# A change to a kernel

A Trainium2 kernel in raw Bass for eight cores. Each change is traced through the code before it is run; then its result is given, and at the end why.

## The inputs

From the reference program:

~~~python
D_MODEL = 1024
BATCH = 8
SEQ = 4096
DEPTH = 4
DEC_BATCH = 32
DEC_SEQ = 32
PAST_LEN = 4096
CHUNK = 64
N_MIXERS = 3
EXPAND = 2
D_INNER = EXPAND * D_MODEL
POOL_WINDOWS = (2, 4, 8, 16)
N_POOL_GROUPS = len(POOL_WINDOWS)
POOL_GROUP = D_INNER // N_POOL_GROUPS
POOL_HIST = max(POOL_WINDOWS) - 1
CONV_WIDTH = 31
CONV_HIST = CONV_WIDTH - 1
SGU_CHUNK = 128
SGU_HEADS = 4
SGU_HEAD_DIM = D_INNER // SGU_HEADS
RMS_EPS = 1e-6
LN_EPS = 1e-5
N_POOL = (DEPTH + 2) // 3
N_CONV = (DEPTH + 1) // 3
N_SGU = DEPTH // 3
kernel_name = 'hybrid_pool_conv_sgu_streaming_step'
def setup_inputs(seed: int = 0) -> dict:
    key = jax.random.key(seed)
    ks = jax.random.split(key, 24)
    nrm = jax.random.normal
    f32 = jnp.float32
    D, E = D_MODEL, D_INNER
    return {
        'x_prompt': nrm(ks[0], (BATCH, SEQ, D), f32),
        'x_sample': nrm(ks[1], (DEC_BATCH, DEC_SEQ, D), f32),
        'state_pool': nrm(ks[2], (N_POOL, DEC_BATCH, POOL_HIST, E), f32),
        'state_conv': 0.5 * nrm(ks[3], (N_CONV, DEC_BATCH, CONV_HIST, E), f32),
        'norm_g': 1.0 + 0.02 * nrm(ks[4], (DEPTH, D), f32),
        'pool_in_w': nrm(ks[5], (N_POOL, D, 2 * E), f32) * D ** -0.5,
        'pool_w': nrm(ks[6], (N_POOL, N_POOL_GROUPS, POOL_GROUP, POOL_GROUP), f32) * POOL_GROUP ** -0.5,
        'pool_scale': 1.0 + 0.02 * nrm(ks[7], (N_POOL, E), f32),
        'pool_out_w': nrm(ks[8], (N_POOL, E, D), f32) * E ** -0.5,
        'conv_in_w': nrm(ks[9], (N_CONV, D, 3 * E), f32) * D ** -0.5,
        'conv_w': nrm(ks[10], (N_CONV, CONV_WIDTH, E), f32) * CONV_WIDTH ** -0.5,
        'conv_b': 0.02 * nrm(ks[11], (N_CONV, E), f32),
        'conv_norm_g': 1.0 + 0.02 * nrm(ks[12], (N_CONV, E), f32),
        'conv_norm_b': 0.02 * nrm(ks[13], (N_CONV, E), f32),
        'conv_out_w': nrm(ks[14], (N_CONV, E, D), f32) * E ** -0.5,
        'sgu_in_w': nrm(ks[15], (N_SGU, D, 3 * E), f32) * D ** -0.5,
        'sgu_norm_g': 1.0 + 0.02 * nrm(ks[16], (N_SGU, E), f32),
        'sgu_norm_b': 0.02 * nrm(ks[17], (N_SGU, E), f32),
        'sgu_w': nrm(ks[18], (N_SGU, SGU_HEADS, SGU_CHUNK, SGU_CHUNK), f32) * SGU_CHUNK ** -0.5,
        'sgu_b': 1.0 + 0.02 * nrm(ks[19], (N_SGU, SGU_HEADS, SGU_CHUNK), f32),
        'sgu_out_w': nrm(ks[20], (N_SGU, E, D), f32) * E ** -0.5,
        'final_g': 1.0 + 0.02 * nrm(ks[21], (D,), f32),
    }
~~~

## The kernel

This version passes the check below. Parts that the changes do not touch are left out, as marked.

~~~python
import numpy as np
from contextlib import ExitStack
import concourse.bass as bass
import concourse.mybir as mybir
from concourse.bass_utils import run_bass_kernel_spmd
F32 = mybir.dt.float32
BF16 = mybir.dt.bfloat16
ALU = mybir.AluOpType
AF = mybir.ActivationFunctionType
D = 1024
E = 2048
SEQ = 4096
NCORE = 8
NSAMP = 4
SLEN = 32
NTOK = SEQ + NSAMP * SLEN
T = 384
NG = NTOK // T
LASTG = NG - 1
NTOT = 4 * NG
PROMPT_LAST = 256
RMS_EPS = 1e-6
LN_EPS = 1e-5
POOL_WINDOWS = (2, 4, 8, 16)
CPAD = 31
# ... lines 26 to 28 left out
SEQN = 31 + T
SEGS = 31 + SLEN
SEQS0 = 31 + PROMPT_LAST
SEQSW = SEQS0 + NSAMP * SEGS
NRES = 16
NRING = 5
NSEQ = 3
# ... lines 36 to 38 left out
NYM = 18
NBIG = 22
NXR = 5
NZP = 5
# ... lines 43 to 48 stand in the diff
P_CONVW = P_PSCALE + 32
P_CONVB = P_CONVW + 512
P_CONVNG = P_CONVB + 16
P_CONVNB = P_CONVNG + 16
P_SGG = P_CONVNB + 16
P_SGB = P_SGG + 16
NPAR = P_SGB + 16
B_RATIO = 0
B_IDENT = B_RATIO + 64
NBC = B_IDENT + 32
# ... lines 59 to 68 left out
        for gq in range(4):
# ... lines 70 to 84 left out
CHUNKS = chunk_names()
CHUNK = {name: i for i, name in enumerate(CHUNKS)}
NCH = len(CHUNKS)
STAGED = [c for gq in range(4) for c in (("wg", 0, gq), ("wt", 0, gq, 0), ("wt", 0, gq, 1))]
STAGED += [("pz", 0, c) for c in range(8)]
CASTS = [("po", 0, m) for m in range(8)]
# ... lines 91 to 96 left out
CASTNO = {name: i for i, name in enumerate(CASTS)}
def layer(n):
    return n // NG
def group(n):
    return n % NG
def resident_slot(name):
    kind = name[0]
    if kind == "pv":
        j, c = name[1], name[2]
        return (c % 2) * 8 + ((0, 1, 2, 3), (2, 6, 3, 7))[j][c // 2]
    if kind == "pz":
        j, c = name[1], name[2]
        return (c % 2) * 8 + ((4, 5, 6, 7), (0, 4, 1, 5))[j][c // 2]
    if kind == "ca":
        return resident_slot(("pv", 0, name[1]))
    if kind == "cg":
        return resident_slot(("pz", 0, name[1]))
    if kind in ("sv", "su"):
        c = name[1]
        half, pr = c % 2, c // 2 + (4 if kind == "su" else 0)
        return resident_slot(("cg" if half else "ca", pr))
    raise KeyError(name)
RESIDENT = [
    [("pv", 0, c) for c in range(8)] + [("pz", 0, c) for c in range(8)],
    [("ca", c) for c in range(8)] + [("cg", c) for c in range(8)],
    [("sv", c) for c in range(8)] + [("su", c) for c in range(8)],
    [("pv", 1, c) for c in range(8)] + [("pz", 1, c) for c in range(8)],
]
def resident_before(l, name):
    return next(c for c in RESIDENT[l - 1] if resident_slot(c) == resident_slot(name))
def stages():
    def norm(n, part):
        if n >= NTOT:
            return
        if part == "sq":
            yield ("sq", n, 0)
            yield ("sq", n, 1)
# ... lines 134 to 144 stand in the diff
            yield ("out", n, m)
            if m > 0:
                yield ("store", n, m - 1)
    def start():
# ... lines 149 to 158 left out
        yield from norm(0, "sq")
        yield ("fold", 0, 1)
# ... lines 161 to 167 stand in the diff
        yield from norm(0, 0)
        yield from norm(0, 1)
# ... lines 170 to 181 left out
    def cast(n, i):
        for k in casts.get((layer(n), group(n), i), []):
            yield ("cast", n, k)
    def pool(n):
# ... lines 186 to 222 stand in the diff
        m, ct = (n, s - lag) if s >= lag else (n - 1, s + 16 - lag)
        if layer(m) == 1:
# ... lines 225 to 242 left out
    def conv(n):
        g = group(n)
        for s in range(16):
# ... lines 246 to 252 left out
            yield from normed(n - 1, s)
# ... lines 254 to 259 stand in the diff
                if s in (1, 2):
                    yield from outs(n - 1, range(4 * s - 4, 4 * s))
                if s == 3:
                    yield ("store", n - 1, 7)
            else:
                if s == 13:
                    yield ("res", n - 1, 0)
                if s == 15:
                    yield from outs(n - 1, (0, 1))
                if s < 3 and g > 1:
# ... lines 270 to 285 stand in the diff
            if s == 4:
# ... lines 287 to 311 left out
        for ct in range(16):
# ... lines 313 to 316 left out
    def sgu(n):
# ... lines 318 to 330 left out
        yield from outs(n - 1, (2, 3))
        yield ("ss", n, 1)
# ... lines 333 to 344 stand in the diff
                yield ("affine", n, 2 * ct)
                yield ("affine", n, 2 * ct + 1)
            yield from cast(n, ct)
            if ct == 3:
# ... lines 349 to 356 stand in the diff
                yield ("fold", 1, FOLDSTEP[ct])
# ... lines 358 to 366 left out
    for n in range(3 * NG, 4 * NG):
# ... lines 368 to 375 stand in the diff
    yield ("y", n, 1)
# ... lines 377 to 390 left out
    for what, n, i in stages():
# ... lines 392 to 404 left out
    def dma(self, name, *key):
        self.count[name] = self.count.get(name, 0) + 16
        self.table[key] = self.count[name]
        return 16
    def at(self, *key):
        return self.known[key] if self.known else 1
# ... lines 411 to 416 left out
    def wait_ge(self, sem, value):
        if self.seen.get(id(sem), 0) < value:
            self.seen[id(sem)] = value
            self.engine.wait_ge(sem, value)
# ... lines 421 to 429 left out
        before = self.holder.get(bank)
# ... lines 431 to 433 left out
    if key[0] in ("v", "z", "gl", "vq", "vhist", "us", "ms", "fin", "mean", "var"):
        return True
    return key[0] == "ss" and key[-1] == 3
def build_once(known):
    nc = bass.Bass("TRN2", target_bir_lowering=False)
    C = Marks(known)
# ... lines 440 to 448 left out
    stconv = dram("stconv", [16, 128, NSAMP * CPAD], F32, "ExternalInput")
# ... lines 450 to 453 left out
    wq = dram("wq", [NCH, 128, 2048], BF16, "Internal")
# ... lines 455 to 457 left out
    def sb(name, shape, dt):
        return es.enter_context(nc.sbuf_tensor(name, shape, dt))
    def semaphore(name):
        return es.enter_context(nc.semaphore(name))
    ps = es.enter_context(nc.psum_tensor("ps", [128, 4096], F32))
    slots = sb("slots", [128, NRES + NRING, 2048], BF16)
    pairs = slots[:, 0:NRES, :].rearrange("p (two e) c -> p two e c", two=2)
    xin = sb("xin", [128, 8, T], F32)
# ... lines 466 to 468 left out
    rs = sb("rs", [128, T], F32)
    par = sb("par", [128, NPAR], F32)
    bc = sb("bc", [128, NBC], F32)
    wm = sb("wm", [128, 2, 4, 128], BF16)
    ones_d = sb("ones_d", [128, 128], BF16)
# ... lines 474 to 480 stand in the diff
    def rf(off, n):
        assert off % 4 == 0 and off // 4 + n <= RW, (off, n, RW)
        return R[:, off // 4:off // 4 + n]
# ... lines 484 to 490 left out
    rsl = rf(o_free, T)
# ... lines 492 to 497 left out
    agb = [rb(o_agb + q * 2 * AGW, AGW) for q in range(NAGB)]
# ... lines 499 to 508 stand in the diff
    bst = [rf(o_bst + i * 128, 24) for i in range(2)]
    mv = [rf(o_bst + 256 + i * 32, 5) for i in range(2)]
# ... lines 511 to 515 left out
    seq = [rf(i * 1664, SEQN) for i in range(NSEQ)]
    seqS = [rf(4992 + i * 2176, SEQSW) for i in range(2)]
    s_buf = [rf(9344 + i * 2176, SEQSW) for i in range(2)]
    d_buf = [rf(13696 + i * 1536, T) for i in range(2)]
# ... lines 520 to 522 left out
    vh = rf(25408, 240).rearrange("p (c r) -> p c r", c=16)
    rsf = rf(26368, T)
# ... lines 525 to 530 stand in the diff
    act_done = semaphore("act_done")
    dve_done = semaphore("dve_done")
    pool_done = semaphore("pool_done")
    const_in = [semaphore("const_in%d" % i) for i in range(4)]
    stage_in = [semaphore("stage_in%d" % i) for i in range(NSTAGE)]
    ring_in = [semaphore("ring_in%d" % i) for i in range(NRING)]
    resident_in = [semaphore("resident_in%d" % i) for i in range(NRES)]
    x_in = [semaphore("x_in%d" % i) for i in range(2)]
    xr_in = [semaphore("xr_in%d" % i) for i in range(NXR)]
    x_out = [semaphore("x_out%d" % i) for i in range(NXR)]
    xr8_in = semaphore("xr8_in")
    y_out = semaphore("y_out")
# ... lines 543 to 549 stand in the diff
    bias_in = semaphore("bias_in")
    affine_in = semaphore("affine_in")
    vn_out = [semaphore("vn_out%d" % i) for i in range(2)]
    cast_done = [semaphore("cast_done%d" % i) for i in range(NCAST)]
# ... lines 554 to 556 left out
    def ymt(n, ct):
        if layer(n) in (0, 3):
            return ym2[:, ct, :] if n % 2 else ym[:, ct, :]
        return ym[:, (NRES * n + ct) % NYM, :]
    def bigt(n, ct):
        return big[(16 * n + ct) % NBIG]
    def bank(b, n, c0=0, p0=0, p1=128):
        return ps[p0:p1, b * 512 + c0:b * 512 + c0 + n]
# ... lines 565 to 572 left out
    def x_source(l):
        return xT if l == 0 else xs[l - 1]
    def xr_slot(n, m):
        return (8 * n + m) % NXR
# ... lines 577 to 580 left out
    def _(e):
        pe = Waiter(e)
        B = Banks()
        def claim(key, b=None):
# ... lines 585 to 594 left out
            inst.then_inc(tile_full, C.up("tile_full", "full", *key))
# ... lines 596 to 620 left out
            C.note(("used", name), C.count["tile_full"])
        pe.wait_ge(pool_done, C.at("consts"))
        for what, n, i in stages():
# ... lines 624 to 747 left out
                    C.note(("used", ("sv", 2 * q)), C.count["tile_full"])
                    C.note(("used", ("sv", 2 * q + 1)), C.count["tile_full"])
# ... lines 750 to 756 left out
            elif what == "ss":
                v = 1 if (group(n) == LASTG and i == 2) else 0
                for hd in range(4):
                    key = (what, n, i, hd)
                    b = claim(key)
                    pe.wait_ge(act_done, C.at("vn", n, i))
                    for m in range(4):
                        inst = e.matmul(bank(b, 128, 128 * m),
# ... lines 765 to 770 stand in the diff
        if layer(n) in (0, 3):
            if n == 1:
                eng.wait_ge(act_done, C.at("converted", len(STAGED) - 1))
# ... lines 774 to 790 left out
        before = 16 * n + ct - NZP
# ... lines 792 to 800 left out
    def _(e):
        act = Waiter(e)
        def done(inst, *key):
            inst.then_inc(act_done, C.up("act_done", *key))
        fed = 12
        def load_ring(upto):
            nonlocal fed
            while fed < min(upto, len(ring_order)):
                name = ring_order[fed]
                k = CASTNO[name]
                act.wait_ge(cast_done[k % NCAST], C.at("cast", k))
                act.wait_ge(tile_full, C.at("ring_used", fed - NRING))
                s = fed % NRING
# ... lines 814 to 819 stand in the diff
            key = (what, n, i)
# ... lines 821 to 834 left out
                     "free", "vhist", n, i)
            elif what == "sq":
                if n == 0:
                    act.wait_ge(const_in[0], 16)
                act.wait_ge(x_in[i], C.at("x_in", n, i))
                if n >= 2:
                    act.wait_ge(tile_full, C.at("h_last", n - 2))
                    if layer(n - 2) == 3:
                        act.wait_ge(tile_full, C.at("full", "fin", n - 2))
                for k in range(4 * i, 4 * i + 4):
                    done(e.activation(out=hk(n, k), in_=xin[:, k, :], func=AF.Square), "sq", n, k)
            elif what == "sqs":
                act.wait_ge(x_in[i // 2], C.at("x_in", n, i // 2))
                if i > 0:
                    act.wait_ge(tile_full, C.at("full", "ms_step", n, i - 1))
                elif n > NG + 1:
                    act.wait_ge(tile_full, C.at("full", "ms_step", n - 1, 3))
                for k in (2 * i, 2 * i + 1):
                    done(e.activation(out=sqs[k % 2], in_=xin[:, k, :], func=AF.Square), "sq", n, k)
            elif what == "root":
# ... lines 855 to 862 stand in the diff
                q = 16 * n + i
                if g != LASTG:
# ... lines 865 to 904 left out
            elif what == "us":
                act.wait_ge(tile_full, C.at("full", *key))
                act.wait_ge(pad_out, 16)
                b = bank_of(*key)
# ... lines 909 to 923 stand in the diff
                    act.wait_ge(tile_full, C.at("full", "mean_step", n, i - 2))
# ... lines 925 to 936 left out
            elif what == "rstd":
# ... lines 938 to 944 stand in the diff
                                  scale=par[:, P_CONVNG + i:P_CONVNG + i + 1]), "swish", n, i)
            elif what == "vs":
# ... lines 947 to 951 left out
                for q in range(4):
                    act.wait_ge(tile_full, C.at("full", "vq", n, i, q))
                    if i >= 2 or n > 2 * NG:
                        before = 3 * n + i - 2
                        act.wait_ge(act_done, C.at("vn", before // 3, before % 3))
# ... lines 957 to 959 left out
# ... lines 960 to 967 stand in the diff
# ... lines 968 to 975 left out
            elif what == "ss":
# ... lines 977 to 983 left out
                for m in range(4):
                    c = 12 + m
                    inst = e.activation(out=spat[:, c, 128 * i:128 * i + 128], in_=bank(b, 128, 128 * m), func=AF.Copy,
                                        scale=par[:, P_SGG + c:P_SGG + c + 1])
                done(inst, "free", *key)
            for r in range(len(ring_chunks(what, n, i))):
                if ring_place[(what, n, i, r)] >= 12:
# ... lines 991 to 996 stand in the diff
        def done(inst, *key):
            inst.then_inc(dve_done, C.up("dve_done", *key))
        for what, n, i in stages():
# ... lines 1000 to 1005 stand in the diff
# ... lines 1006 to 1009 left out
            elif what == "fold":
                slot = resident_slot(("pv", n, 2 * i))
                for dt in range(8):
                    key = ("fold", n, i, dt)
                    dve.wait_ge(tile_full, C.at("full", *key))
                    if n == 1 and dt == 0:
                        for c in (2 * i, 2 * i + 1):
                            dve.wait_ge(tile_full, C.at("used", resident_before(3, ("pv", 1, c))))
# ... lines 1018 to 1068 stand in the diff
                if l == 3:
                    dve.wait_ge(xr8_in, C.at("xr8_in", n))
                    dst = xr8[:, i, :]
                else:
                    s = xr_slot(n, i)
# ... lines 1074 to 1084 stand in the diff
                                                op0=ALU.mult, op1=ALU.mult), "y", n, k)
            elif what == "a":
                dve.wait_ge(tile_full, C.at("full", *key))
                dve.wait_ge(act_done, C.at("free", "gl", n, i))
# ... lines 1089 to 1096 left out
                else:
                    e.scalar_tensor_tensor(out=agb[q][:, 0:PROMPT_LAST], in0=t[:, 0:PROMPT_LAST], scalar=1.0,
                                           in1=bank(b, PROMPT_LAST), op0=ALU.add, op1=ALU.mult)
                    e.scalar_tensor_tensor(out=by_sample(agb[q][:, PROMPT_LAST:AGW], CPAD, SLEN),
# ... lines 1101 to 1109 stand in the diff
                    c32 = cso[i % 2].rearrange("p (s f) -> p s f", f=30)
# ... lines 1111 to 1119 left out
            elif what == "taps":
# ... lines 1121 to 1126 left out
                b, pc = bank_of(*key), P_CONVB + i
                np_ = T if g != LASTG else PROMPT_LAST
# ... lines 1129 to 1134 left out
                done(inst, "free", *key)
# ... lines 1136 to 1146 stand in the diff
                t = (3 * n + i) % 2
                before = 3 * n + i - 2
                for q in range(4):
                    dve.wait_ge(act_done, C.at("free", "vq", n, i, q))
                    done(e.bn_stats(out=bst[t][:, 6 * q:6 * q + 6], in_=vraw[t][:, 512 * q:512 * q + 512]), "bst", n, i, q)
                dve.wait_ge(dve_done, C.at("bst", n, i, 3))
                if before >= 6 * NG:
                    dve.wait_ge(act_done, C.at("vn", before // 3, before % 3))
# ... lines 1155 to 1163 stand in the diff
                dve.wait_ge(tile_full, C.at("full", "bias", n))
# ... lines 1165 to 1198 left out
                done(e.tensor_tensor(out=zf, in0=bank(bank_of(*key), T), in1=zf, op=ALU.mult), "free", *key)
# ... lines 1200 to 1208 left out
    def _(e):
        pool = Waiter(e)
        def done(inst, *key):
            inst.then_inc(pool_done, C.up("pool_done", *key))
# ... lines 1213 to 1218 left out
        for what, n, i in stages():
# ... lines 1220 to 1262 left out
            elif what == "su":
# ... lines 1264 to 1266 left out
                done(e.tensor_tensor(out=ymt(n, i), in0=spat[:, i, :], in1=gate_factor(n, i), op=ALU.mult), "ym", n, i)
# ... lines 1268 to 1274 stand in the diff
                    pool.wait_ge(cast_done[i % NCAST], C.at("cast", i - NCAST))
                e.dma_start(out=wq[c], in_=wst[c]).then_inc(cast_done[i % NCAST],
                                                            C.dma(("cast_done", i % NCAST), "cast", i))
# ... lines 1278 to 1294 stand in the diff
            if before >= 0:
                sp.wait_ge(x_out[s], C.at("x_out", before // 8, before % 8))
            else:
                sp.wait_ge(dve_done, C.at("wm"))
            e.dma_start(out=xr[:, s, :], in_=x_source(layer(n))[m, :, columns(n)]).then_inc(
                xr_in[s], C.dma(("xr_in", s), "xr_in", n, m))
        for what, n, i in stages():
            l, g = layer(n), group(n)
            if what == "staged":
                if i >= NSTAGE:
                    sp.wait_ge(act_done, C.at("converted", i - NSTAGE))
# ... lines 1306 to 1320 stand in the diff
            elif what == "wm":
                e.dma_start(out=sgw32, in_=sgwT).then_inc(const_in[2], 16)
                e.dma_start(out=mask, in_=bcin[:, B_MASK:B_MASK + 128]).then_inc(const_in[3], 16)
                sp.wait_ge(pool_done, C.at("consts"))
# ... lines 1325 to 1341 left out
            elif what == "store":
                if l < 3:
                    s = xr_slot(n, i)
                    sp.wait_ge(dve_done, C.at("free", "out", n, i))
                    e.dma_start(out=xs[l][i, :, columns(n)], in_=xr[:, s, :]).then_inc(
                        x_out[s], C.dma(("x_out", s), "x_out", n, i))
            elif what == "y" and i == 1:
# ... lines 1349 to 1376 stand in the diff
                e.dma_start(out=asc[i, :, CPAD + g * T:CPAD + g * T + w], in_=agb[q][:, 0:w]).then_inc(
# ... lines 1378 to 1434 left out
        kind, at = name[0], name[1:]
# ... lines 1436 to 1445 left out
        elif kind in ("ca", "cg", "cz"):
# ... lines 1447 to 1449 left out
        elif kind in ("su", "sv", "sz"):
# ... lines 1451 to 1457 left out
_PROG = {}
# ... lines 1459 to 1464 left out
    par = np.zeros((128, NPAR), np.float32)
# ... lines 1466 to 1484 left out
    for gq, w in enumerate(POOL_WINDOWS):
# ... lines 1486 to 1497 left out
        smp = x_sample[NSAMP * c:NSAMP * (c + 1)].reshape(NSAMP * SLEN, D)
        xt[:, :, SEQ:] = smp.T.reshape(8, 128, NSAMP * SLEN)
        sp = state_pool[:, NSAMP * c:NSAMP * (c + 1)]
        sp = sp.transpose(0, 3, 1, 2).reshape(2, 16, 128, NSAMP * 15).transpose(0, 2, 1, 3).reshape(2, 128, 960)
        sc = state_conv[0, NSAMP * c:NSAMP * (c + 1)]
        stc = np.zeros((16, 128, NSAMP, CPAD), np.float32)
# ... lines 1504 to 1508 left out
    res = run_bass_kernel_spmd(_PROG["p"], in_maps, core_ids=list(range(NCORE)))
# ... lines 1510 to 1534 left out
~~~

## The check

Each version is built for the chip and then run in the instruction-level simulator with its race detector on. The run must end, and the outputs must be finite and agree with the reference within bounds. A version can fail by a data race, a semaphore race, a deadlock, NaN or inf, wrong values, a read of memory that it has not written, or a refusal by the build. The simulator fills memory that was never written with NaN and refuses most reads of bytes that still belong to an earlier tile. The race detector takes semaphore waits and drains, with what follows from them, as order. Queue order serves between TensorE's matmuls and transposes, except in the row-tile case below; on another engine it does not order a compute instruction's write after an earlier compute instruction's read, whatever the distance. It also counts as data races, when nothing orders them, two engines on one PSUM bank and 32-partition quadrant, reads included; two matmuls from different row tiles of one tiling mode into one bank and quadrant; and two Pool instructions in which different Q7 cores both read or both write the same 16 partitions, the cores being counted from each operand's start partition. A wait on an engine's compute instruction covers its earlier compute instructions. Most reads of SBUF or PSUM bytes last written under another tensor's name are refused, padding included.

## Change 1, to the kernel above

~~~diff
--- before.py
+++ after.py
@@ -43,6 +43,7 @@
 NGL = 2
 NCAST = 8
 NSTAGE = 3
+NSTC = 4
 P_NORMG = 0
 P_FINALG = P_NORMG + 32
 P_PSCALE = P_FINALG + 8
@@ -134,11 +135,9 @@
         elif part == "ms":
             yield ("ms", n, 0)
             yield ("root", n, 0)
-        elif part == "rs":
-            yield ("rs", n, 0)
         else:
             yield ("h", n, part)
-            if part == 1 and 0 < n < NTOT - 1:
+            if part == 1 and 0 < n < NTOT - 1 and layer(n - 1) != 1:
                 yield ("xin", n + 1, 0)
     def outs(n, ms):
         for m in ms:
@@ -161,7 +160,6 @@
         for k in (8, 9, 10):
             yield ("staged", 0, k)
         yield from norm(0, "ms")
-        yield from norm(0, "rs")
         yield ("fold", 0, 2)
         for k in (11, 12, 13):
             yield ("staged", 0, k)
@@ -186,37 +184,46 @@
         l, g = layer(n), group(n)
         for ct in range(16):
             yield ("v", n, ct)
-            if ct == 0 and n > 0:
+            if ct == 0 and n > 0 and (l == 0 or g == 0):
                 yield ("res", n - 1, 0)
             yield ("z", n, ct)
             if n == 0 and ct < 5:
                 yield ("staged", 0, 15 + ct)
-            if n == 0 and ct == 5:
+            if n == 0 and ct == 3:
                 yield ("xin", 1, 0)
-            yield ("mix", n, ct)
+            yield ("sum", n, ct)
+            if ct > 0:
+                yield ("gate", n, ct - 1)
+            elif g > 0:
+                yield ("gate", n - 1, 15)
+            yield ("diff", n, ct)
             yield from cast(n, ct)
             if n == LASTG and ct % 2 == 1:
                 yield ("swap", n, ct // 2)
-            if 2 <= ct < 6 and n > 0:
-                yield from outs(n - 1, (2 * ct - 4, 2 * ct - 3))
-            if ct == 6 and n > 0:
+            if 2 <= ct < 10 and n > 0:
+                yield from outs(n - 1, (ct - 2,))
+            if ct == 10 and n > 0:
                 yield ("store", n - 1, 7)
-                if l == 3 and g > 0:
+            if l == 3 and g > 0:
+                if 3 <= ct < 11:
+                    yield ("fin_sq", n - 1, ct - 3)
+                if ct == 11:
                     yield ("fin_ms", n - 1, 0)
-            if ct == 7 and l == 3 and g > 0:
-                yield ("fin", n - 1, 0)
-            if ct in (8, 9) and l == 3 and g > 0:
-                yield ("y", n - 1, ct - 8)
-            if ct == 8:
+                    yield ("fin", n - 1, 0)
+                if ct in (12, 13):
+                    yield ("y", n - 1, ct - 12)
+            if l == 3 and ct == 15 and g < LASTG:
+                yield ("res", n, 0)
+            if ct == 11:
                 yield from norm(n + 1, "sq")
-            if ct == 10:
+            if ct == 12:
                 yield from norm(n + 1, "ms")
-            if ct == 11:
-                yield from norm(n + 1, "rs")
-            if ct in (12, 13):
-                yield from norm(n + 1, ct - 12)
+            if ct in (13, 14):
+                yield from norm(n + 1, ct - 13)
             if g == LASTG and ct % 2 == 1:
                 yield ("us", n, ct // 2)
+        if g == LASTG:
+            yield ("gate", n, 15)
     ZSTEP = {9: (0, 3), 10: (3, 6), 11: (6, 9), 12: (9, 12), 13: (12, 16)}
     CENTRE = {4: (0, 2), 5: (2, 7), 6: (7, 12), 7: (12, 16)}
     def behind(what, n, s, lag):
@@ -254,6 +261,16 @@
             yield from cast(n, s)
             if g == LASTG and s % 2 == 1:
                 yield ("swap", n, s // 2)
+            if 8 <= s < 12:
+                yield ("sqs", n + 1, s - 8)
+            if 9 <= s < 13:
+                yield ("mss", n + 1, s - 9)
+            if s == 12:
+                yield ("root", n + 1, 0)
+            if s in (14, 15):
+                yield from norm(n + 1, s - 14)
+            if s == 1:
+                yield ("xin", n + 1, 0)
             if g == 0:
                 if s == 0:
                     yield ("res", n - 1, 0)
@@ -270,16 +287,6 @@
                     yield from outs(n - 2, (2 * s + 2, 2 * s + 3))
                 if s == 3 and g > 1:
                     yield ("store", n - 2, 7)
-            if 8 <= s < 12:
-                yield ("sqs", n + 1, s - 8)
-            if 9 <= s < 13:
-                yield ("mss", n + 1, s - 9)
-            if s == 12:
-                yield ("root", n + 1, 0)
-            if s == 13:
-                yield from norm(n + 1, "rs")
-            if s in (14, 15):
-                yield from norm(n + 1, s - 14)
     def conv_drain(n):
         for s in range(5):
             yield from behind("c16", n + 1, s, 5)
@@ -333,12 +340,13 @@
         yield from outs(n - 1, (4, 5))
         yield ("ss", n, 2)
         yield from outs(n - 1, (6, 7))
-        if g == LASTG:
-            for c in range(8):
-                yield ("swap", n, c)
         for ct in range(16):
             yield ("z", n, ct)
             yield ("su", n, ct)
+            if n == 2 * NG and ct == 0:
+                yield ("xin", n + 1, 0)
+            if g == LASTG and ct % 2 == 1:
+                yield ("swap", n, ct // 2)
             if ct == 0:
                 yield ("store", n - 1, 7)
             if g == LASTG and ct < 8:
@@ -349,8 +357,6 @@
                 yield from norm(n + 1, "sq")
             if ct == 6:
                 yield from norm(n + 1, "ms")
-            if ct == 7:
-                yield from norm(n + 1, "rs")
             if ct in (8, 9):
                 yield from norm(n + 1, ct - 8)
             if g == LASTG and ct in FOLDSTEP:
@@ -368,8 +374,9 @@
         yield from pool(n)
     n = 4 * NG - 1
     yield ("res", n, 0)
-    yield from outs(n, range(8))
-    yield ("store", n, 7)
+    for m in range(8):
+        yield ("out", n, m)
+        yield ("fin_sq", n, m)
     yield ("fin_ms", n, 0)
     yield ("fin", n, 0)
     yield ("y", n, 0)
@@ -474,7 +481,7 @@
     ones_e = sb("ones_e", [128, 128], BF16)
     ones_1 = sb("ones_1", [128, 128], BF16)
     epsb = sb("epsb", [128, 2], F32)
-    RW = (212863 - 12 - (NRES + NRING) * 4096 - 12288 - 12352 - NYM * 768 - NXR * 1536 - 1536
+    RW = (212863 - 12 - (NRES + NRING) * 4096 - 12288 - 12352 - NYM * 768 - NXR * 1536 - 1536 - 32
           - (NPAR + NBC) * 4 - 2048 - 768 - 8) // 128 * 32
     R = sb("scratch", [128, RW], F32)
     RB = R[:, :].bitcast(BF16)
@@ -499,10 +506,10 @@
     o_wdt = o_agb + NAGB * 2 * AGW
     wdt = [rb(o_wdt + i * 2048, 1024) for i in range(NWD)]
     o_cso = o_wdt + NWD * 2048
-    o_sqs = o_cso + 1200 + 2 * 496
+    o_sqs = o_cso + 1200 + NSTC * 496
     sqs = [rb(o_sqs + i * 768, T) for i in range(2)]
     cso = [rf(o_cso + i * 600, 150) for i in range(2)]
-    stc = [rf(o_cso + 1200 + i * 496, NSAMP * CPAD) for i in range(2)]
+    stc = [rf(o_cso + 1200 + i * 496, NSAMP * CPAD) for i in range(NSTC)]
     spat = rf(0, 16 * T).rearrange("p (c t) -> p c t", t=T)
     bt = rf(24576, 2048).rearrange("p (c t) -> p c t", t=128)
     o_bst = o_ash + 16384 + 2 * 4096
@@ -525,6 +532,7 @@
     xr8 = rf(o_ash, 8 * T).rearrange("p (c t) -> p c t", t=T)
     stage = [rf(o_ash + i * 8192, 2048) for i in range(NSTAGE)]
     sgw32 = xr[:, 0:3, :].rearrange("p a b -> p (a b)")[:, 0:1024].rearrange("p (v h i) -> p v h i", v=2, h=4)
+    psh = sb("psh", [128, 8], F32)
     mask = xr[:, 3, 0:128]
     pad_src = rb(20608, 16 * CPAD)
     tile_full = semaphore("tile_full")
@@ -543,7 +551,7 @@
     a_out = [semaphore("a_out%d" % i) for i in range(NAGB)]
     ash_in = [semaphore("ash_in%d" % i) for i in range(NASH)]
     pad_out = semaphore("pad_out")
-    stconv_in = [semaphore("stconv_in%d" % i) for i in range(2)]
+    stconv_in = [semaphore("stconv_in%d" % i) for i in range(NSTC)]
     conv_state_out = [semaphore("conv_state_out%d" % i) for i in range(2)]
     pool_state_in = semaphore("pool_state_in")
     pool_state_out = semaphore("pool_state_out")
@@ -765,6 +773,18 @@
                                         lhsT=vnb[(3 * n + i) % 2][:, (4 * hd + m) * 128:(4 * hd + m + 1) * 128],
                                         rhs=wm[:, v, hd, :], start=True, stop=True)
                     full(inst, *key)
+    def columns(n):
+        return slice(group(n) * T, group(n) * T + T)
+    def load_rows(eng, e, n):
+        if n > 0:
+            eng.wait_ge(dve_done, C.at("h", n - 1, 7))
+        if layer(n) > 0:
+            for m in range(8):
+                eng.wait_ge(x_out[xr_slot(n - NG, m)], C.at("x_out", n - NG, m))
+        for hf in range(2):
+            e.dma_start(out=xin[:, 4 * hf:4 * hf + 4, :],
+                        in_=x_source(layer(n))[4 * hf:4 * hf + 4, :, columns(n)].rearrange("k p t -> p k t")).then_inc(
+                x_in[hf], C.dma(("x_in", hf), "x_in", n, hf))
     def by_sample(ap, off, width):
         return ap.rearrange("p (s f) -> p s f", f=SEGS)[:, :, off:off + width]
     def rows_written(eng, n, ct):
@@ -814,6 +834,13 @@
                 e.dma_start(out=slots[:, ring_slot(fed), :], in_=wq[CHUNK[name]]).then_inc(
                     ring_in[s], C.dma(("ring_in", s), "ring_in", fed))
                 fed += 1
+        def load_resident(l, name):
+            k = CASTNO[name]
+            act.wait_ge(cast_done[k % NCAST], C.at("cast", k))
+            act.wait_ge(tile_full, C.at("used", resident_before(l, name)))
+            s = resident_slot(name)
+            e.dma_start(out=slots[:, s, :], in_=wq[CHUNK[name]]).then_inc(
+                resident_in[s], C.dma(("resident_in", s), "resident_in", name))
         act.wait_ge(pool_done, C.at("consts"))
         for what, n, i in stages():
             l, g = layer(n), group(n)
@@ -855,8 +882,10 @@
                 act.wait_ge(tile_full, C.at("full", "ms", n))
                 if n > 0:
                     act.wait_ge(dve_done, C.at("h", n - 1, 7))
-                done(e.activation(out=rs[:, :], in_=bank(7, T), func=AF.Sqrt, bias=epsb[:, 0:1], scale=1.0),
+                done(e.activation(out=rs[:, :], in_=bank(7, T), func=AF.Ln, bias=epsb[:, 0:1], scale=1.0),
                      "free", "ms", n)
+                act.wait_ge(act_done, C.at("free", "ms", n))
+                done(e.activation(out=rs[:, :], in_=rs[:, :], func=AF.Exp, scale=-0.5), "rs", n)
             elif what == "v":
                 act.wait_ge(tile_full, C.at("full", *key))
                 b = bank_of(*key)
@@ -909,15 +938,17 @@
                 done(e.activation(out=ust[:, 2 * i:2 * i + 2, :],
                                   in_=bank(b, 256).rearrange("p (c f) -> p c f", f=128)[:, :, 0:75], func=AF.Copy),
                      "free", *key)
-            elif what == "out" and l == 3:
-                act.wait_ge(dve_done, C.at("free", *key))
+            elif what == "fin_sq":
+                act.wait_ge(dve_done, C.at("free", "out", n, i))
                 act.wait_ge(tile_full, C.at("h_last", n))
                 done(e.activation(out=hk(n, i), in_=xr8[:, i, :], func=AF.Square), "fin_sq", n, i)
             elif what == "fin":
                 act.wait_ge(tile_full, C.at("full", "fin", n))
                 if g > 0:
                     act.wait_ge(dve_done, C.at("y", n - 1, 7))
-                done(e.activation(out=rsf, in_=bank(6, T), func=AF.Sqrt, bias=epsb[:, 0:1], scale=1.0), "free", "fin", n)
+                done(e.activation(out=rsf, in_=bank(6, T), func=AF.Ln, bias=epsb[:, 0:1], scale=1.0), "free", "fin", n)
+                act.wait_ge(act_done, C.at("free", "fin", n))
+                done(e.activation(out=rsf, in_=rsf, func=AF.Exp, scale=-0.5), "rsf", n)
             elif what == "c16":
                 act.wait_ge(dve_done, C.at("free", "taps", n, i))
                 if i >= 2:
@@ -938,7 +969,9 @@
                 act.wait_ge(tile_full, C.at("full", "var_step", n, 15))
                 if n > NG:
                     act.wait_ge(dve_done, C.at("scaled", n - 1, 15))
-                done(e.activation(out=rsl, in_=bank(7, T), func=AF.Sqrt, bias=epsb[:, 1:2], scale=1.0), "free", "var", n)
+                done(e.activation(out=rsl, in_=bank(7, T), func=AF.Ln, bias=epsb[:, 1:2], scale=1.0), "free", "var", n)
+                act.wait_ge(act_done, C.at("free", "var", n))
+                done(e.activation(out=rsl, in_=rsl, func=AF.Exp, scale=-0.5), "rsl", n)
             elif what == "swish":
                 act.wait_ge(dve_done, C.at("scaled", n, i))
                 done(e.activation(out=bigt(n, i), in_=bigt(n, i), func=AF.Silu, bias=par[:, P_CONVNB + i:P_CONVNB + i + 1],
@@ -960,8 +993,10 @@
             elif what == "vn":
                 t = (3 * n + i) % 2
                 act.wait_ge(dve_done, C.at("stats", n, i))
-                done(e.activation(out=mv[t][:, 2:3], in_=mv[t][:, 1:2], func=AF.Sqrt, bias=epsb[:, 1:2], scale=1.0),
-                     "vstd", n, i)
+                done(e.activation(out=mv[t][:, 2:3], in_=mv[t][:, 1:2], func=AF.Ln, bias=epsb[:, 1:2], scale=1.0),
+                     "vln", n, i)
+                act.wait_ge(act_done, C.at("vln", n, i))
+                done(e.activation(out=mv[t][:, 3:4], in_=mv[t][:, 2:3], func=AF.Exp, scale=-0.5), "vrstd", n, i)
                 act.wait_ge(dve_done, C.at("vnmr", n, i))
                 act.wait_ge(act_done, C.at("free", "vq", n, i, 3))
                 if i >= 2 or n > 2 * NG:
@@ -991,6 +1026,18 @@
                     load_ring(ring_place[(what, n, i, r)] + NRING)
             if what == "z" and (n, i) in FIRST_RING:
                 load_ring(13 + FIRST_RING.index((n, i)))
+            if what == "swap":
+                if l == 0:
+                    load_resident(1, ("ca", i))
+                    load_resident(1, ("cg", i))
+                elif l == 1:
+                    for name in RESIDENT[2]:
+                        if resident_before(2, name) in (("ca", i), ("cg", i)):
+                            load_resident(2, name)
+                else:
+                    load_resident(3, ("pz", 1, i))
+            elif what == "xin" and n > NG and layer(n - 2) == 1:
+                load_rows(act, e, n)
     @blk.vector
     def _(e):
         dve = Waiter(e)
@@ -1000,6 +1047,12 @@
             l, g = layer(n), group(n)
             key = (what, n, i)
             if what == "wm":
+                dve.wait_ge(const_in[0], 16)
+                for j in range(2):
+                    inst = e.tensor_scalar(out=psh[:, 4 * j:4 * j + 4], in0=par[:, P_PSCALE + 16 * j:P_PSCALE + 16 * j + 4],
+                                           scalar1=0.5, scalar2=None, op0=ALU.mult)
+                done(inst, "psh")
+                dve.wait_ge(dve_done, C.at("psh"))
                 dve.wait_ge(const_in[1], 16)
                 dve.wait_ge(const_in[2], 16)
                 dve.wait_ge(const_in[3], 16)
@@ -1018,51 +1071,64 @@
                     done(e.tensor_copy(out=pairs[:, :, slot, dt * 256:dt * 256 + 256],
                                        in_=bank(bank_of(*key), 512).rearrange("p (two c) -> p two c", two=2)),
                          "free", *key)
-            elif what == "rs":
-                dve.wait_ge(act_done, C.at("free", "ms", n))
-                done(e.reciprocal(out=rs[:, :], in_=rs[:, :]), "rs", n)
             elif what == "h":
                 if n == 0:
                     dve.wait_ge(const_in[0], 16)
-                dve.wait_ge(dve_done, C.at("rs", n))
+                dve.wait_ge(act_done, C.at("rs", n))
                 if n >= 2:
                     dve.wait_ge(tile_full, C.at("h_last", n - 2))
                 for k in range(4 * i, 4 * i + 4):
                     done(e.scalar_tensor_tensor(out=hk(n, k), in0=xin[:, k, :],
                                                 scalar=par[:, P_NORMG + 8 * l + k:P_NORMG + 8 * l + k + 1], in1=rs[:, :],
                                                 op0=ALU.mult, op1=ALU.mult), "h", n, k)
-            elif what == "mix":
+            elif what == "sum":
+                w = POOL_WINDOWS[i // 4]
+                sbuf = s_buf[i % 2]
+                row, W = (seq[(16 * n + i) % NSEQ], SEQN) if g != LASTG else (seqS[i % 2], SEQSW)
+                dve.wait_ge(act_done, C.at("row", n, i))
+                if w > 2:
+                    done(e.tensor_tensor_scan(out=sbuf[:, 0:W - 16], data0=row[:, 16:W], data1=row[:, 16 - w:W - w],
+                                              initial=0.0, op0=ALU.add, op1=ALU.subtract), "sum", n, i)
+                    if g == 0:
+                        gq = i // 4
+                        dve.wait_ge(dve_done, C.at("sum", n, i))
+                        done(e.tensor_tensor(out=sbuf[:, 15:30], in0=sbuf[:, 15:30],
+                                             in1=bc[:, B_RATIO + gq * 16:B_RATIO + gq * 16 + 15], op=ALU.mult), "sum", n, i)
+            elif what == "diff":
                 w = POOL_WINDOWS[i // 4]
                 sbuf = s_buf[i % 2]
                 dbuf = d_buf[i % 2]
-                row, W = (seq[(16 * n + i) % NSEQ], SEQN) if g != LASTG else (seqS[i % 2], SEQSW)
-                dve.wait_ge(act_done, C.at("row", n, i))
+                row = seq[(16 * n + i) % NSEQ] if g != LASTG else seqS[i % 2]
+                np_ = T if g != LASTG else PROMPT_LAST
+                smp = dbuf[:, PROMPT_LAST:T].rearrange("p (s f) -> p s f", f=SLEN)
                 if w == 2:
-                    done(e.tensor_tensor(out=sbuf[:, 15:W - 16], in0=row[:, 31:W], in1=row[:, 30:W - 1], op=ALU.add),
-                         "sum", n, i)
+                    inst = e.tensor_tensor(out=dbuf[:, 0:np_], in0=row[:, 30:30 + np_], in1=row[:, 31:31 + np_],
+                                           op=ALU.subtract)
+                    if g == LASTG:
+                        inst = e.tensor_tensor(out=smp, in0=by_sample(row[:, SEQS0:SEQSW], 30, SLEN),
+                                               in1=by_sample(row[:, SEQS0:SEQSW], 31, SLEN), op=ALU.subtract)
+                    if g == 0:
+                        done(inst, "diff0", n, i)
+                        dve.wait_ge(dve_done, C.at("diff0", n, i))
+                        inst = e.memset(dbuf[:, 0:1], 0.0)
                 else:
-                    done(e.tensor_tensor_scan(out=sbuf[:, 0:W - 16], data0=row[:, 16:W], data1=row[:, 16 - w:W - w],
-                                              initial=0.0, op0=ALU.add, op1=ALU.subtract), "sum", n, i)
-                dve.wait_ge(dve_done, C.at("sum", n, i))
-                if g == 0:
-                    gq = i // 4
-                    done(e.tensor_tensor(out=sbuf[:, 15:30], in0=sbuf[:, 15:30],
-                                         in1=bc[:, B_RATIO + gq * 16:B_RATIO + gq * 16 + 15], op=ALU.mult), "ratio", n, i)
-                    dve.wait_ge(dve_done, C.at("ratio", n, i))
-                np_ = T if g != LASTG else PROMPT_LAST
-                inst = e.scalar_tensor_tensor(out=dbuf[:, 0:np_], in0=sbuf[:, 15:15 + np_], scalar=1.0 / w,
-                                              in1=row[:, 31:31 + np_], op0=ALU.mult, op1=ALU.subtract)
-                if g == LASTG:
-                    inst = e.scalar_tensor_tensor(out=dbuf[:, PROMPT_LAST:T].rearrange("p (s f) -> p s f", f=SLEN),
-                                                  in0=by_sample(sbuf[:, SEQS0 - 16:SEQSW - 16], 31, SLEN), scalar=1.0 / w,
-                                                  in1=by_sample(row[:, SEQS0:SEQSW], 31, SLEN),
-                                                  op0=ALU.mult, op1=ALU.subtract)
+                    dve.wait_ge(dve_done, C.at("sum", n, i))
+                    inst = e.scalar_tensor_tensor(out=dbuf[:, 0:np_], in0=sbuf[:, 15:15 + np_], scalar=1.0 / w,
+                                                  in1=row[:, 31:31 + np_], op0=ALU.mult, op1=ALU.subtract)
+                    if g == LASTG:
+                        inst = e.scalar_tensor_tensor(out=smp, in0=by_sample(sbuf[:, SEQS0 - 16:SEQSW - 16], 31, SLEN),
+                                                      scalar=1.0 / w, in1=by_sample(row[:, SEQS0:SEQSW], 31, SLEN),
+                                                      op0=ALU.mult, op1=ALU.subtract)
                 done(inst, "d", n, i)
+            elif what == "gate":
                 dve.wait_ge(dve_done, C.at("d", n, i))
                 dve.wait_ge(act_done, C.at("free", "z", n, i))
                 rows_written(dve, n, i)
-                pc = P_PSCALE + (l // 3) * 16 + i
-                done(e.scalar_tensor_tensor(out=ymt(n, i), in0=dbuf[:, :], scalar=par[:, pc:pc + 1],
+                if i < 4:
+                    scale = psh[:, 4 * (l // 3) + i:4 * (l // 3) + i + 1]
+                else:
+                    scale = par[:, P_PSCALE + (l // 3) * 16 + i:P_PSCALE + (l // 3) * 16 + i + 1]
+                done(e.scalar_tensor_tensor(out=ymt(n, i), in0=d_buf[i % 2][:, :], scalar=scale,
                                             in1=gate_factor(n, i), op0=ALU.mult, op1=ALU.mult), "ym", n, i)
             elif what == "out":
                 dve.wait_ge(tile_full, C.at("full", *key))
@@ -1074,11 +1140,8 @@
                     dve.wait_ge(xr_in[s], C.at("xr_in", n, i))
                     dst = xr[:, s, :]
                 done(e.tensor_tensor(out=dst, in0=bank(bank_of(*key), T), in1=dst, op=ALU.add), "free", *key)
-            elif what == "fin":
-                dve.wait_ge(act_done, C.at("free", "fin", n))
-                done(e.reciprocal(out=rsf, in_=rsf), "rsf", n)
             elif what == "y":
-                dve.wait_ge(dve_done, C.at("rsf", n))
+                dve.wait_ge(act_done, C.at("rsf", n))
                 for k in range(4 * i, 4 * i + 4):
                     done(e.scalar_tensor_tensor(out=xr8[:, k, :], in0=xr8[:, k, :],
                                                 scalar=par[:, P_FINALG + k:P_FINALG + k + 1], in1=rsf,
@@ -1101,9 +1164,9 @@
                                            in0=t[:, PROMPT_LAST:T].rearrange("p (s f) -> p s f", f=SLEN), scalar=1.0,
                                            in1=bank(b, NSAMP * SLEN, PROMPT_LAST).rearrange("p (s f) -> p s f", f=SLEN),
                                            op0=ALU.add, op1=ALU.mult)
-                    dve.wait_ge(stconv_in[i % 2], C.at("stconv_in", i))
+                    dve.wait_ge(stconv_in[i % NSTC], C.at("stconv_in", i))
                     e.tensor_scalar(out=by_sample(agb[q][:, PROMPT_LAST:AGW], 0, CPAD),
-                                    in0=stc[i % 2].rearrange("p (s f) -> p s f", f=CPAD), scalar1=2.0, scalar2=None,
+                                    in0=stc[i % NSTC].rearrange("p (s f) -> p s f", f=CPAD), scalar1=2.0, scalar2=None,
                                     op0=ALU.mult)
                     if i >= 2:
                         dve.wait_ge(conv_state_out[i % 2], C.at("conv_state_out", i - 2))
@@ -1136,11 +1199,8 @@
             elif what == "centre":
                 dve.wait_ge(act_done, C.at("free", "mean", n))
                 done(e.tensor_tensor(out=bigt(n, i), in0=bigt(n, i), in1=meanb, op=ALU.subtract), "centred", n, i)
-            elif what == "rstd":
-                dve.wait_ge(act_done, C.at("free", "var", n))
-                done(e.reciprocal(out=rsl, in_=rsl), "rsl", n)
             elif what == "swish":
-                dve.wait_ge(dve_done, C.at("rsl", n))
+                dve.wait_ge(act_done, C.at("rsl", n))
                 dve.wait_ge(act_done, C.at("sq16", n, i))
                 done(e.tensor_tensor(out=bigt(n, i), in0=bigt(n, i), in1=rsl, op=ALU.mult), "scaled", n, i)
             elif what == "vs":
@@ -1155,9 +1215,7 @@
                 done(e.bn_aggr(out=mv[t][:, 0:2], in_=bst[t][:, 0:24]), "stats", n, i)
             elif what == "vn":
                 t = (3 * n + i) % 2
-                dve.wait_ge(act_done, C.at("vstd", n, i))
-                done(e.reciprocal(out=mv[t][:, 3:4], in_=mv[t][:, 2:3]), "vrec", n, i)
-                dve.wait_ge(dve_done, C.at("vrec", n, i))
+                dve.wait_ge(act_done, C.at("vrstd", n, i))
                 done(e.scalar_tensor_tensor(out=mv[t][:, 4:5], in0=mv[t][:, 0:1], scalar=-1.0, in1=mv[t][:, 3:4],
                                             op0=ALU.mult, op1=ALU.mult), "vnmr", n, i)
             elif what == "bias":
@@ -1268,7 +1326,7 @@
             elif what == "cast":
                 c = CHUNK[CASTS[i]]
                 if l == 0 and g == 0:
-                    pool.wait_ge(act_done, C.at("converted", min(15 + i, 19)))
+                    pool.wait_ge(act_done, C.at("converted", len(STAGED) - 1))
                 elif l == 0:
                     pool.wait_ge(dve_done, C.at("ym", n, (i - 8) % 5 * 3 + 2))
                 if i >= NCAST:
@@ -1278,17 +1336,6 @@
     @blk.sync
     def _(e):
         sp = Waiter(e)
-        def cast_ready(name):
-            k = CASTNO[name]
-            sp.wait_ge(cast_done[k % NCAST], C.at("cast", k))
-        def load_resident(l, name):
-            cast_ready(name)
-            sp.wait_ge(tile_full, C.at("used", resident_before(l, name)))
-            s = resident_slot(name)
-            e.dma_start(out=slots[:, s, :], in_=wq[CHUNK[name]]).then_inc(
-                resident_in[s], C.dma(("resident_in", s), "resident_in", name))
-        def columns(n):
-            return slice(group(n) * T, group(n) * T + T)
         def load_residual(n, m):
             s = xr_slot(n, m)
             before = 8 * n + m - NXR
@@ -1306,15 +1353,8 @@
                 e.dma_start(out=stage[i % NSTAGE], in_=wst[CHUNK[STAGED[i]]]).then_inc(
                     stage_in[i % NSTAGE], C.dma(("stage_in", i % NSTAGE), "stage_in", i))
             elif what == "xin":
-                if n > 0:
-                    sp.wait_ge(dve_done, C.at("h", n - 1, 7))
-                if l > 0:
-                    for m in range(8):
-                        sp.wait_ge(x_out[xr_slot(n - NG, m)], C.at("x_out", n - NG, m))
-                for hf in range(2):
-                    e.dma_start(out=xin[:, 4 * hf:4 * hf + 4, :],
-                                in_=x_source(l)[4 * hf:4 * hf + 4, :, columns(n)].rearrange("k p t -> p k t")).then_inc(
-                        x_in[hf], C.dma(("x_in", hf), "x_in", n, hf))
+                if n <= NG or layer(n - 2) != 1:
+                    load_rows(sp, e, n)
                 if n == 0:
                     e.dma_start(out=par[:, :], in_=params).then_inc(const_in[0], 16)
                     e.dma_start(out=bc[:, :], in_=bcin[:, 0:NBC]).then_inc(const_in[1], 16)
@@ -1349,28 +1389,18 @@
                 sp.wait_ge(dve_done, C.at("y", n, 7))
                 e.dma_start(out=yT[:, :, columns(n)].rearrange("k p t -> p k t"), in_=xr8).then_inc(
                     y_out, C.dma("y_out", "y_out", n))
-            elif what == "swap":
-                if l == 0:
-                    load_resident(1, ("ca", i))
-                    load_resident(1, ("cg", i))
-                elif l == 1:
-                    for name in RESIDENT[2]:
-                        if resident_before(2, name) in (("ca", i), ("cg", i)):
-                            load_resident(2, name)
-                else:
-                    load_resident(3, ("pz", 1, i))
             elif what == "us" and i == 7:
                 sp.wait_ge(act_done, C.at("free", "us", n, 7))
                 e.dma_start(out=o_pool[l // 3], in_=ust.rearrange("p c r -> p (c r)")).then_inc(
                     pool_state_out, C.dma("pool_state_out", "pool_state_out", l // 3))
             elif what == "a":
                 if g == LASTG:
-                    for ct in ((0, 1) if i == 0 else (i + 1,)):
+                    for ct in (range(NSTC) if i == 0 else (i + NSTC - 1,)):
                         if ct < 16:
-                            if ct >= 2:
-                                sp.wait_ge(dve_done, C.at("free", "a", n, ct - 2))
-                            e.dma_start(out=stc[ct % 2], in_=stconv[ct]).then_inc(
-                                stconv_in[ct % 2], C.dma(("stconv_in", ct % 2), "stconv_in", ct))
+                            if ct >= NSTC:
+                                sp.wait_ge(dve_done, C.at("free", "a", n, ct - NSTC))
+                            e.dma_start(out=stc[ct % NSTC], in_=stconv[ct]).then_inc(
+                                stconv_in[ct % NSTC], C.dma(("stconv_in", ct % NSTC), "stconv_in", ct))
                 w = T if g != LASTG else AGW
                 q = (16 * n + i) % NAGB
                 sp.wait_ge(dve_done, C.at("free", "a", n, i))
~~~

### Trace

1. Hunks in order.
- NSTC = 4 is added.
- `norm` loses part "rs", and its `xin` gains the guard `layer(n - 1) != 1`.
- `pool` replaces `mix` by `sum`, `gate` (one column late) and `diff`, and moves `out`, `fin_sq`, `fin` and `norm`.
- `conv` moves sqs/mss/root earlier in the step and adds `xin` at s == 1. `sgu` adds `xin` at n == 2*NG and interleaves `swap`.
- The tail interleaves `out` and `fin_sq`.
- RW shrinks by 32 bytes, `stc` and `stconv_in` go from 2 to 4, and `psh` [128, 8] is new.
- `load_rows` is shared by SP and ACT; `load_resident` moves to ACT.
- Sqrt plus reciprocal becomes Ln plus Exp(-0.5) on ACT for rs, rsf, rsl and mv.
- The DVE branches `rs`, `fin` and `rstd` go. The cast wait becomes the last `converted`.

2. Does `psh` have a writer before its readers? DVE at "wm" waits `const_in[0], 16`, writes both halves from `par`, signals "psh" and waits for it itself. The readers are DVE `gate` instructions behind that wait. The params DMA is issued by SP under `xin` 0, next to the bc DMA on `const_in[1]`, which DVE already awaited. The 32 bytes are taken out of RW.

3. Is the w == 2 arithmetic right? 0.5*(row30+row31) - row31 equals 0.5*(row30-row31). `diff` computes row30 - row31 and `psh` carries the 0.5 for i < 4. In group 0 the first token must give 0, which `memset(dbuf[:, 0:1], 0.0)` does after waiting "diff0". "diff0" and "d" are distinct keys, so that wait is satisfied by the earlier instruction.

4. Is `d_buf` protected with `gate` delayed? Middle trip, ct = 6: `diff` 6 writes d_buf[0], last read by `gate` 4. The DVE order is gate 4, diff 5, sum 6, gate 5, diff 6. `gate` 5 waits for "d" 5, which comes after gate 4 in the count, so the write is ordered. For ct = 2, where no sum is issued, the same wait in `gate` 1 on "d" 1 covers gate 0. At ct = 0 of a later group, `gate(n-1, 15)` waits on "d"(n-1, 15), which covers gate(n-1, 14). `s_buf` 6 was last read by diff 4, and gate 4 waited for "d" 4. Both buffers hold, and the last group drains through the extra `("gate", n, 15)`.

5. Are the two instructions in `sum` for group 0 keyed soundly? The lines are:
`done(e.tensor_tensor_scan(...), "sum", n, i)`
`dve.wait_ge(dve_done, C.at("sum", n, i))`
`done(e.tensor_tensor(out=sbuf[:, 15:30], ...), "sum", n, i)`.
The removed code used "sum" for the scan and "ratio" for the multiply. Now one key is signalled twice.
`at` returns `self.known[key]`, a value from a completed earlier build. The body of `up` is left out. Its printed sibling `dma` does `self.table[key] = self.count[name]`, so a second use overwrites the first.

6. By hand, n = 0. For i = 0 to 3, w == 2 and `sum` issues nothing, so those columns pass. At i = 4, w = 4 and g == 0. Let dve_done stand at k before the scan. The scan's increment makes it k+1 and table["sum",0,4] = k+1. The multiply's makes it k+2 and table["sum",0,4] = k+2.
In the final build `C.at("sum", 0, 4)` is therefore k+2 at both places. The wait in front of the multiply asks for dve_done >= k+2 when only k+1 increments precede it. The missing one belongs to the multiply itself, which sits behind the wait on the same engine. All increments of dve_done printed here come from DVE's own `done`, so nothing else can supply it. `Waiter.wait_ge` skips only values already seen, and k+2 has not been seen. DVE stops in the first group, at column 4.

7. Could a different `up` rescue it? If it kept the first value, the wait would pass, but `diff` would wait only for k+1 and read `sbuf[:, 15:...]` with the multiply unordered. That is a read-after-write race, since the Trainium skill's Vector engine page says a same-engine read after write is not made safe by the pipeline drain. If it rejected duplicates, the build would refuse. No plausible form gives a sound order; overwriting agrees with the printed `dma`.

8. Does each `xin` load occur once? NG = 4224/384 = 11. `pool(10)` at ct == 14 runs norm(11, 1); layer(10) is 0, so it yields ("xin", 12). Then `conv(11)` at s == 1 yields ("xin", 12) again. For n = 12, layer(10) != 1, so SP calls `load_rows` twice. The second call's waits, on h(11, 7) and x_out of layer 0, do not include the first call's x_in. Two DMAs then write the same xin halves and raise the same `x_in[hf]`. This is a duplicate, in layer 1, well after column 4 of group 0.

9. Later loads: norm(12) has layer(11) = 1 and skips; conv(12) yields xin 13, which ACT loads. The last of these, xin 23, comes from `sgu` at n == 22. Those are single.

10. Ln/Exp: rs is written after h(n-1, 7), Exp waits for Ln through "free","ms", and `h` waits act_done "rs". rsl and rsf follow the same shape, and mv uses columns 2 and 3 with "vln" and "vrstd". These are ordered and finite for positive sums plus eps.

11. `stc`: for i = 0 tiles 0 to 3 load; later ct = i + 3 waits for "a" ct - 4 = i - 1. The slots line up at ct % 4, and the last load, ct = 15, is issued at i = 12.

12. Weighing. The self-wait in step 6 lies on every schedule and is met in group 0 of layer 0. The duplicate load of step 8 has its place behind the stalled DVE. The forecast is a hang: the Vector engine waits on an increment that only its own next instruction can give. The uncertainty is the unseen body of `up`.

Verdict before the run: it deadlocks (chance of passing: 4 in 100).

### Result

The version deadlocked.

~~~text
DeadlockException: Deadlock detected!
simulate(): machine quiescent with 5 timeline(s) still parked — deadlock:
  Core 0: ACT waits for SP, SP waits for ACT.
  Core 0: ACT is stuck at I-32194 (EventSemaphore, just before kernel.py:872): x_in0 (Sem132) is 16 and must be >= 192. SP I-47905 (DMACopy, kernel.py:785) would add 16, but comes 21 instructions after I-47884, where SP is stuck; 43 more instructions would add to it.
  Core 0: SP is stuck at I-47884 (EventSemaphore, just before kernel.py:1353): act_done (Sem101) is 9 and must be >= 19. ACT I-32195 (Activation, kernel.py:872) would add 1, but comes 1 instruction after I-32194, where ACT is stuck; 3251 more instructions would add to it.
  Core 0: PL is stuck at I-46436 (EventSemaphore, just before kernel.py:1334): act_done (Sem101) is 9 and must be >= 49. ACT I-32195 (Activation, kernel.py:872) would add 1, but comes 1 instruction after I-32194, where ACT is stuck; 3251 more instructions would add to it.
  Core 0: DVE is stuck at I-39692 (EventSemaphore, just before kernel.py:1071): tile_full (Sem100) is 15 and must be >= 16. PE I-149 (Matmult, kernel.py:652) would add 1, but comes 4 instructions after I-145, where PE is stuck; 2889 more instructions would add to it.
  Core 0: PE is stuck at I-145 (EventSemaphore, just before kernel.py:652): act_done (Sem101) is 9 and must be >= 18. ACT I-32195 (Activation, kernel.py:872) would add 1, but comes 1 instruction after I-32194, where ACT is stuck; 3251 more instructions would add to it.
~~~

## Trying a fix

ACT's first Square waits for x_in0 >= 192, but only 16 arrives. `C.dma` counts in tracing order, and `@blk.scalar` is evidently traced before `@blk.sync`. Moving `xin` 13 to 23 to ACT books 11 * 16 = 176 first, so SP's load for n = 0 is recorded as 192. SP, Pool, PE and DVE then wait behind ACT's act_done of 9. A repair must give each load its execution-order count. Every load follows `h` of n - 1, so 16 * (n + 1) is that count; noting it in `load_rows` serves every reader, left-out ones included. This needs one load per n, so the duplicate of `xin` 12 (step 8) goes. The double use of "sum" (steps 5 and 6), likely hidden behind this stop, also gets its own key.

~~~diff
--- before.py
+++ after.py
@@ -270,5 +270,5 @@
             if s in (14, 15):
                 yield from norm(n + 1, s - 14)
-            if s == 1:
+            if s == 1 and g > 0:
                 yield ("xin", n + 1, 0)
             if g == 0:
@@ -785,5 +785,6 @@
             e.dma_start(out=xin[:, 4 * hf:4 * hf + 4, :],
                         in_=x_source(layer(n))[4 * hf:4 * hf + 4, :, columns(n)].rearrange("k p t -> p k t")).then_inc(
-                x_in[hf], C.dma(("x_in", hf), "x_in", n, hf))
+                x_in[hf], 16)
+            C.note(("x_in", n, hf), 16 * (n + 1))
     def by_sample(ap, off, width):
         return ap.rearrange("p (s f) -> p s f", f=SEGS)[:, :, off:off + width]
@@ -1094,5 +1095,5 @@
                         dve.wait_ge(dve_done, C.at("sum", n, i))
                         done(e.tensor_tensor(out=sbuf[:, 15:30], in0=sbuf[:, 15:30],
-                                             in1=bc[:, B_RATIO + gq * 16:B_RATIO + gq * 16 + 15], op=ALU.mult), "sum", n, i)
+                                             in1=bc[:, B_RATIO + gq * 16:B_RATIO + gq * 16 + 15], op=ALU.mult), "ratio", n, i)
             elif what == "diff":
                 w = POOL_WINDOWS[i // 4]
@@ -1113,5 +1114,5 @@
                         inst = e.memset(dbuf[:, 0:1], 0.0)
                 else:
-                    dve.wait_ge(dve_done, C.at("sum", n, i))
+                    dve.wait_ge(dve_done, C.at("ratio" if g == 0 else "sum", n, i))
                     inst = e.scalar_tensor_tensor(out=dbuf[:, 0:np_], in0=sbuf[:, 15:15 + np_], scalar=1.0 / w,
                                                   in1=row[:, 31:31 + np_], op0=ALU.mult, op1=ALU.subtract)
~~~

The wait for n = 0 becomes 16, which SP's first load supplies, and the loads of n = 13 to 23 on ACT continue the count in order. Each n is now loaded once, and `diff` waits for the multiply in group 0 and for the scan elsewhere. No space is added. The risk lies in left-out lines: a wait on "mix" keys, scratch shared between layers, or bank order after the reordering of stages. Chance of passing: 72 in 100.

The patched version passed the check.

The pass confirms the counting cause and, with it, a program without this deadlock; the patched version was not run on a chip. The patch cures the fault and keeps the loads on both engines, adding no wait to them. The guard and the "ratio" key were not tested alone. The literal count now relies on one load per n, in order. The waits in `sq` and `sqs` could carry it instead. The name `@blk.scalar` is not printed: only the body's place before `@blk.sync` is.

## Why change 1 failed

The rule is in the code: `C.dma` numbers increments in the order in which the program is traced, while the semaphore counts them in the order in which they land. Before the change SP alone issued the loads on `x_in[hf]`, each after the first behind its wait for `h` of n - 1, so both orders agreed. A count written by n holds because each load after the first waits for `h` of n - 1. A chip would hang as well, since the emitted wait itself asks for the wrong count.

The trace in hindsight. The hang came about by another cause than the one forecast. Steps 8 and 9 listed the loads but never the counts that `C.dma` gives them.

Step 6, "DVE stops in the first group, at column 4": false. DVE parked earlier, in `fold`, wanting tile_full 16 with 15 there. Step 12, "met in group 0 of layer 0": false of this run, for the same reason. Its forecast that DVE waits on an increment of its own is false too: the message has DVE waiting for PE, and PE for ACT.

Step 1, "RW shrinks by 32 bytes", and step 2, "The 32 bytes are taken out of RW": false, though harmless. The expression in front of `// 128 * 32` goes from 73291 to 73259, and both round down to 572 blocks, so RW stays at 18304.

Steps 5 to 7 rested on the left-out body of `up`. The doubled "sum" key was never reached in a run, and the patched version gives the multiply its own key, so the passing run does not settle what the doubled key would have done. Step 8's double load of n = 12 is confirmed by the count: 44 loads plus one, less the one done, is the message's 1 + 43. The patched version removes it.

To carry over. When a change lets a second engine issue DMAs on a semaphore whose wait values come from a build-time counter, compare the order in which the engine bodies are traced with the order in which the DMAs land, starting at the first wait.
